# A change to a kernel

A Trainium2 kernel in Tile. Each change is traced through the code before it is run; then its result is given, and at the end why.

## The reference

~~~python
import jax, jax.numpy as jnp
from jax import lax
import numpy as np
D_MODEL = 1024
BATCH = 1
SEQ = 1024
DEPTH = 1
N_HEADS = 8
HEAD_DIM = 64
ATTN_WIDTH = N_HEADS * HEAD_DIM
N_IDX_HEADS = 8
IDX_DIM = 64
TOPK_MAX = 256
Q_BLOCK = 128
CONV_CH = 512
CONV_KERNEL = 31
D_FF = -(-8 * D_MODEL // (3 * 256)) * 256
PLE_DIM = 256
EPS = 1e-6
IN_SIZES = (ATTN_WIDTH, ATTN_WIDTH, ATTN_WIDTH, N_IDX_HEADS * IDX_DIM, IDX_DIM,
            N_IDX_HEADS, 2 * CONV_CH, D_MODEL, D_MODEL)
IN_WIDTH = sum(IN_SIZES)
kernel_name = "hybrid_dsa_conformer_gated_block"
def _split_points():
    pts, acc = [], 0
    for s in IN_SIZES[:-1]:
        acc += s
        pts.append(acc)
    return pts
def rms_norm(x, g):
    xf = x.astype(jnp.float32)
    y = xf * lax.rsqrt(jnp.mean(xf * xf, axis=-1, keepdims=True) + EPS)
    return (y * g.astype(jnp.float32)).astype(x.dtype)
def layer_norm(x, g, b):
    xf = x.astype(jnp.float32)
    mu = jnp.mean(xf, axis=-1, keepdims=True)
    var = jnp.mean(jnp.square(xf - mu), axis=-1, keepdims=True)
    y = (xf - mu) * lax.rsqrt(var + EPS)
    return (y * g.astype(jnp.float32) + b.astype(jnp.float32)).astype(x.dtype)
def dsa_attention(q, k, v, qi, ki, wi, topk):
    B, S, H, D = q.shape
    nb = S // Q_BLOCK
    key_pos = jnp.arange(S)
    q = q * (D ** -0.5)
    wi = wi * (N_IDX_HEADS ** -0.5)
    def block(n):
        t0 = n * Q_BLOCK
        qb = lax.dynamic_slice_in_dim(q, t0, Q_BLOCK, axis=1)
        qib = lax.dynamic_slice_in_dim(qi, t0, Q_BLOCK, axis=1)
        wib = lax.dynamic_slice_in_dim(wi, t0, Q_BLOCK, axis=1)
        qpos = t0 + jnp.arange(Q_BLOCK)
        causal = key_pos[None, :] <= qpos[:, None]
        rel = jax.nn.relu(jnp.einsum('bqhd,bsd->bqhs', qib, ki).astype(jnp.float32)
                          * (IDX_DIM ** -0.5))
        score = jnp.einsum('bqhs,bqh->bqs', rel, wib.astype(jnp.float32))
        score = jnp.where(causal[None], score, -jnp.inf)
        _, idx = lax.top_k(score, topk)
        ksel = jax.vmap(lambda kb, ib: kb[ib])(k, idx)
        vsel = jax.vmap(lambda vb, ib: vb[ib])(v, idx)
        logits = jnp.einsum('bqhd,bqkhd->bqhk', qb, ksel).astype(jnp.float32)
        valid = idx <= qpos[None, :, None]
        logits = jnp.where(valid[:, :, None, :], logits, -jnp.inf)
        probs = jax.nn.softmax(logits, axis=-1).astype(v.dtype)
        return jnp.einsum('bqhk,bqkhd->bqhd', probs, vsel)
    out = lax.map(block, jnp.arange(nb))
    return out.transpose(1, 0, 2, 3, 4).reshape(B, S, H * D)
def conformer_conv(u, conv_w, conv_b, ln_g, ln_b):
    a, g = jnp.split(u, 2, axis=-1)
    glu = a * jax.nn.sigmoid(g)
    y = lax.conv_general_dilated(
        glu, conv_w.astype(glu.dtype), window_strides=(1,),
        padding=[(CONV_KERNEL - 1, 0)],
        dimension_numbers=('NWC', 'WIO', 'NWC'),
        feature_group_count=CONV_CH)
    y = y + conv_b
    y = layer_norm(y, ln_g, ln_b)
    return jax.nn.silu(y)
def setup_inputs(seed: int = 0) -> dict:
    key = jax.random.key(seed)
    ks = jax.random.split(key, 24)
    f32 = jnp.float32
    def nrm(k, shape, fan_in):
        return jax.random.normal(k, shape, f32) * (fan_in ** -0.5)
    def gain(k, shape):
        return 1.0 + 0.01 * jax.random.normal(k, shape, f32)
    L = DEPTH
    return {
        "x": jax.random.normal(ks[0], (BATCH, SEQ, D_MODEL), f32),
        "p": jax.random.normal(ks[1], (DEPTH, BATCH, SEQ, PLE_DIM), f32),
        "g_mix": gain(ks[2], (L, D_MODEL)),
        "w_in": nrm(ks[3], (L, D_MODEL, IN_WIDTH), D_MODEL),
        "g_q": gain(ks[4], (L, HEAD_DIM)),
        "g_k": gain(ks[5], (L, HEAD_DIM)),
        "conv_w": nrm(ks[6], (L, CONV_KERNEL, 1, CONV_CH), CONV_KERNEL),
        "conv_b": 0.01 * jax.random.normal(ks[7], (L, CONV_CH), f32),
        "conv_ln_g": gain(ks[8], (L, CONV_CH)),
        "conv_ln_b": 0.01 * jax.random.normal(ks[9], (L, CONV_CH), f32),
        "w_attn_o": nrm(ks[10], (L, ATTN_WIDTH, D_MODEL), ATTN_WIDTH),
        "w_conv_o": nrm(ks[11], (L, CONV_CH, D_MODEL), CONV_CH),
        "w_out": nrm(ks[12], (L, D_MODEL, D_MODEL), D_MODEL),
        "g_ffn": gain(ks[13], (L, D_MODEL)),
        "w_ffn_gate": nrm(ks[14], (L, D_MODEL, D_FF), D_MODEL),
        "w_ffn_up": nrm(ks[15], (L, D_MODEL, D_FF), D_MODEL),
        "w_ffn_down": nrm(ks[16], (L, D_FF, D_MODEL), D_FF),
        "g_ple": gain(ks[17], (L, D_MODEL)),
        "w_ple_gate": nrm(ks[18], (L, D_MODEL, D_MODEL), D_MODEL),
        "w_ple_proj": nrm(ks[19], (L, PLE_DIM, D_MODEL), PLE_DIM),
    }
def reference(x, p, g_mix, w_in, g_q, g_k, conv_w, conv_b, conv_ln_g, conv_ln_b,
              w_attn_o, w_conv_o, w_out, g_ffn, w_ffn_gate, w_ffn_up, w_ffn_down,
              g_ple, w_ple_gate, w_ple_proj):
    B, S, _ = x.shape
    topk = min(TOPK_MAX, S // 4)
    pts = _split_points()
    for i in range(DEPTH):
        h = rms_norm(x, g_mix[i])
        proj = h @ w_in[i]
        q, k, v, qi, ki, wi, conv_in, gate_a, gate_c = jnp.split(proj, pts, axis=-1)
        q = rms_norm(q.reshape(B, S, N_HEADS, HEAD_DIM), g_q[i])
        k = rms_norm(k.reshape(B, S, N_HEADS, HEAD_DIM), g_k[i])
        v = v.reshape(B, S, N_HEADS, HEAD_DIM)
        qi = qi.reshape(B, S, N_IDX_HEADS, IDX_DIM)
        attn = dsa_attention(q, k, v, qi, ki, wi, topk)
        conv = conformer_conv(conv_in, conv_w[i], conv_b[i],
                              conv_ln_g[i], conv_ln_b[i])
        merged = (jax.nn.sigmoid(gate_a) * (attn @ w_attn_o[i])
                  + jax.nn.sigmoid(gate_c) * (conv @ w_conv_o[i]))
        x = x + merged @ w_out[i]
        hf = rms_norm(x, g_ffn[i])
        x = x + (jax.nn.silu(hf @ w_ffn_gate[i]) * (hf @ w_ffn_up[i])) @ w_ffn_down[i]
        hp = rms_norm(x, g_ple[i])
        x = x + jax.nn.sigmoid(hp @ w_ple_gate[i]) * (p[i] @ w_ple_proj[i])
    return x
_first_inputs = setup_inputs
def setup_inputs(seed=0):
    import zlib
    import numpy as np
    out = dict(_first_inputs(seed))
    spreads = {}
    factors = {}
    for name, (base, spread) in spreads.items():
        noise = np.random.default_rng([zlib.crc32(name.encode()), seed]).standard_normal(out[name].shape)
        drawn = base * np.exp(spread * noise) if base else spread * noise
        out[name] = __import__('jax').numpy.asarray(drawn.astype(out[name].dtype))
    for name, factor in factors.items():
        out[name] = (out[name] * factor).astype(out[name].dtype)
    return out
_narrow_inputs = setup_inputs
def setup_inputs(seed=0):
    out = dict(_narrow_inputs(seed))
    wider = {'g_mix': 9.93,
     'g_q': 12.0,
     'g_k': 12.0,
     'conv_b': 9.81,
     'conv_ln_g': 12.0,
     'conv_ln_b': 12.0,
     'g_ffn': 9.35,
     'g_ple': 12.0}
    for name, times in wider.items():
        mean = out[name].mean()
        out[name] = (mean + times * (out[name] - mean)).astype(out[name].dtype)
    return out
_drawn_inputs = setup_inputs
def setup_inputs(seed=0):
    import zlib
    import numpy as np
    out = dict(_drawn_inputs(seed))
    spreads = {}
    factors = {'g_q': 7.135, 'g_k': 6.148, 'g_ple': 3.017}
    for name, (base, spread) in spreads.items():
        noise = np.random.default_rng([zlib.crc32(name.encode()), seed]).standard_normal(out[name].shape)
        drawn = base * np.exp(spread * noise) if base else spread * noise
        out[name] = __import__('jax').numpy.asarray(drawn.astype(out[name].dtype))
    for name, factor in factors.items():
        out[name] = (out[name] * factor).astype(out[name].dtype)
    return out
~~~

## The kernel

This version passes the check below. Parts that the changes do not touch are left out, as marked.

~~~python
from contextlib import ExitStack
import numpy as np
import concourse.bacc as bacc
import concourse.bass as bass
import concourse.tile as tile
from concourse import mybir
from concourse._compat import with_exitstack
from concourse.bass_utils import run_bass_kernel_spmd
from concourse.masks import make_identity
F32 = mybir.dt.float32
FR = mybir.dt.float32r
BF16 = mybir.dt.bfloat16
F16 = mybir.dt.float16
I32 = mybir.dt.int32
AF = mybir.ActivationFunctionType
ALU = mybir.AluOpType
PSUM = bass.MemoryType.PSUM
DRAM = bass.MemoryType.DRAM
P = 128
S = 1024
D = 1024
H = 512
NH = 8
HD = 64
CC = 512
TAPS = 31
TOPK = 256
EPS = 1e-6
BIG = 3.0e38
NEG = -1.0e30
PSCALE = 4096.0
UNITS = 38
WBUFS = 3
RAWS = 2
SQ_N = (2, 2, 2, 2, 0, 0, 0, 0)
IX1 = (0, 0, 1, 1, 1, 1, 1, 1)
IXT = (0, 2, 2, 2, 2, 2, 3, 3)
MIX = 'iitci' * 8
C_T1, C_T2, C_C = (2, 2, 2), (0, 1, 1), (0, 4, 4)
G_C = (3, 4) * 8
K_T1, K_T2, K_C, K_D = (3, 50, 50, 50), (1, 1, 2, 50), (3, 3, 3, 3), (5, 5, 5, 5)
V_C, V_D, V_NORM = (3, 4, 4, 60), (4, 6, 6, 60), (0, 0, 0, 1)
FILL = (2, 2, 2, 2, 2, 1, 1, 1)
CHUNKS = ((0, 1), (2, 3, 4, 5), (6, 7, 8, 9), (10, 11, 12, 13), (14, 15, 16, 17), (18, 19, 20, 21))
DOWN = [0, 2, 6, 10, 14, 18]
V_MIX, V_FFN, V_PLE = 0, 8, 16
V_GQ, V_GK = 24, 25
V_CB, V_LG, V_LB = 26, 30, 34
V_CW = 38
V_N = 38 + 4 * TAPS
@with_exitstack
def tile_layer(ctx: ExitStack, tc: tile.TileContext, A, out):
    nc = tc.nc
    pe, dve, act, pool, sp = nc.tensor, nc.vector, nc.scalar, nc.gpsimd, nc.sync
    cp = ctx.enter_context(tc.tile_pool(name="const", bufs=1))
    up = ctx.enter_context(tc.tile_pool(name="units", bufs=UNITS))
    wp = ctx.enter_context(tc.tile_pool(name="weights", bufs=WBUFS))
    gp = ctx.enter_context(tc.tile_pool(name="psg", bufs=2, space=PSUM))
    mp = ctx.enter_context(tc.tile_pool(name="psm", bufs=3, space=PSUM))
    fp = ctx.enter_context(tc.tile_pool(name="psf", bufs=1, space=PSUM))
    dp = ctx.enter_context(tc.tile_pool(name="spill", bufs=1, space=DRAM))
    cnt = [0]
    def nm(s):
        cnt[0] += 1
        return f"{s}_{cnt[0]}"
    def U(name="u", dt=F32, shape=(P, S)):
        return up.tile(list(shape), dt, tag="u", name=nm(name))
    def C(shape, dt=F32, name="c"):
        n = nm(name)
        return cp.tile(list(shape), dt, tag=n, name=n)
    def PG():
        return gp.tile([P, S], F32, tag="g", name=nm("g"))
    def PM(shape=(P, 512)):
        return mp.tile(list(shape), F32, tag="m", name=nm("m"))
# ... lines 75 to 77 left out
    ones = C((P, 1), name="ones")
    pool.memset(ones, 1.0)
    mhalf = C((P, 64), name="mhalf")
    pool.memset(mhalf, -0.5)
    headsel = C((P, 2), name="headsel")
    pool.memset(headsel, 0.0)
    for u in range(2):
        pool.memset(headsel[64 * u:64 * u + 64, u:u + 1], 1.0)
    def pump(gen, k=1):
        for _ in range(k):
            next(gen, None)
    def chain(*gens):
        for g in gens:
            yield from g
    def mv(dst, src):
        sp.dma_start(dst.bitcast(F32), src.bitcast(F32))
    def vec(c):
        return vecs[:, c:c + 1]
    def load_w(src):
        n = src.shape[-1]
        raw = wp.tile([P, S], F32, tag="raw", name=nm("raw"), bufs=RAWS)[:, :n]
        sp.dma_start(raw, src)
        return raw
    def split_w(raw, lo_eng):
        n = raw.shape[-1]
        hi = wp.tile([P, S], FR, tag="whi", name=nm("whi"))[:, :n]
        lo = wp.tile([P, S], FR, tag="wlo", name=nm("wlo"))[:, :n]
        act.activation(hi, raw, AF.Copy)
        lo_eng.tensor_tensor(lo, raw, hi.bitcast(F32), op=ALU.subtract)
        return hi, lo
    HV = [slice(0, 512), slice(512, 1024)]
    plan, loaded, made = [], [], []
    def want(name, i=None, eng=None):
        plan.append((name, i, eng or pool))
    def load(n):
        while len(loaded) < min(n, len(plan)):
            n_, i_, _ = plan[len(loaded)]
            loaded.append(load_w(A[n_] if i_ is None else A[n_][i_]))
    def stage(n):
        while len(made) < min(n, len(plan)):
            load(len(made) + 1)
            made.append(split_w(loaded[len(made)], plan[len(made)][2]))
    def weights(name, i=None, ahead=2):
        at_ = weights.at
        assert plan[at_][:2] == (name, i), (plan[at_], name, i)
        stage(at_ + ahead)
        load(at_ + ahead + 1)
        weights.at += 1
        t = made[at_]
        made[at_] = None
        return t
    weights.at = 0
    def split_x(hi, lo, x, lo_eng=None):
        act.activation(hi, x, AF.Copy)
        (lo_eng or dve).tensor_tensor(lo, x, hi.bitcast(F32), op=ALU.subtract)
    def gemm(groups, W, X, k0=0, k1=None, fill=None, per=()):
        K = len(W)
        for k in range(k0, K if k1 is None else k1):
            if fill is not None:
                pump(fill, per[k])
            for t, (wi, xi) in enumerate(((0, 0), (0, 1), (1, 0))):
                for ps, sl in groups:
                    pe.matmul(ps, lhsT=W[k][wi], rhs=X[k][xi][:, sl],
                              start=(k == 0 and t == 0), stop=(k == K - 1 and t == 2))
    def halves(ps):
        return [(ps[:, 0:512], slice(0, 512)), (ps[:, 512:1024], slice(512, 1024))]
    def wk(wt, K, off=0, width=P, stride=P):
        return [(wt[0][:, off + k * stride: off + k * stride + width],
                 wt[1][:, off + k * stride: off + k * stride + width]) for k in range(K)]
    def rstd_of(sumsq_ps, scale, width):
        ms = up.tile([P, 64], F32, tag="s64", name=nm("ms"), bufs=4)[:, :width]
        dve.tensor_scalar(ms, sumsq_ps, scale, EPS, op0=ALU.mult, op1=ALU.add)
        r = up.tile([P, 64], F32, tag="s64", name=nm("r"), bufs=4)[:, :width]
        pool.tensor_tensor(r, ms, mhalf[:, :width], op=ALU.pow)
        return r
    def colsum(x, tbs):
        ps = PM()
        for i, tb in enumerate(tbs):
            pe.matmul(ps[:, i:i + 1], lhsT=x[:, tb * P:(tb + 1) * P], rhs=ones,
                      start=True, stop=True)
        return ps[:, :len(tbs)]
    def replicate(r, n):
        reps = []
        for h in range(0, n, 4):
            ps = PM()
            for i in range(4):
                pe.transpose(ps[:, i * P:(i + 1) * P], r[:, h + i:h + i + 1].to_broadcast([P, P]), ident)
            reps.append(ps)
        return reps
    def accum_sq(ss, x, sl):
        sq = U("sq")
        act.activation(sq[:, sl], x[:, sl], AF.Square)
        if ss[0] is None:
            ss[0] = sq
        else:
            dve.tensor_tensor(ss[0][:, sl], ss[0][:, sl], sq[:, sl], op=ALU.add)
    def rms_stats(acc, hs):
        tbs = list(range(hs[0] * 4, hs[-1] * 4 + 4))
        return rstd_of(colsum(acc, tbs), 1.0 / D, len(tbs))
    def rms_apply(xs, gcol, hs, HI, LO, r):
        sl = slice(hs[0] * 512, hs[-1] * 512 + 512)
        rep = replicate(r, 4 * len(hs))
        h, prev = None, None
        for k in range(len(xs) + 1):
            if k < len(xs):
                h = U("h")
                for r_, hf in zip(rep, hs):
                    s_ = HV[hf]
                    dve.scalar_tensor_tensor(h[:, s_], xs[k][:, s_], vec(gcol + k), r_, op0=ALU.mult, op1=ALU.mult)
            if prev is not None:
                split_x(HI[k - 1][:, sl], LO[k - 1][:, sl], prev[:, sl], pool if k % 2 else dve)
            prev = h
            yield
    for i in range(2):
        want("w_pp", i, pool if i else dve)
    want("w_kiwi")
    for i in range(4):
        want("w_qi", i)
    for i in range(4):
        want("w_ca", i)
        want("w_cg", i)
    for n in range(8):
        want("w_ga", n)
        want("w_gc", n)
    for name in ("w_k", "w_v", "w_q", "w_co", "w_ao"):
        for i in range(4):
            want(name, i, dve if name in ("w_q", "w_v") else pool)
    for i in range(16):
        want("w_out", i % 8, dve)
    for ci, fs in enumerate(CHUNKS):
        for f in fs * (2 if ci == 0 else 1):
            want("w_fg", f, dve)
            want("w_fu", f, dve)
        for i in list(range(len(fs))) * (2 if ci == len(CHUNKS) - 1 else 1):
            want("w_fd", DOWN[ci] + i, dve)
    for i in range(16):
        want("w_pg", i % 8, dve)
    xs = []
    spill_pw = []
# ... lines 217 to 222 left out
    def x_loads(n):
        for _ in range(n):
            t = U("x")
            sp.dma_start(t, A["xT"][len(xs)])
            xs.append(t)
    def pw_block(n, pT, then):
        ps = PG()
        wt = wk(ppw[n // 4], 2, off=(n % 4) * 256)
        if n:
            gemm(halves(ps), wt, pT)
        else:
            for h in halves(ps):
                gemm([h], wt, pT)
        then()
        o = U("pw")
        if n in (1, 3):
            dve.tensor_copy(o, ps)
        else:
            act.activation(o, ps, AF.Copy)
        d = dp.tile([P, S], F32, tag=f"pw{n}", name=nm("pw"))
        sp.dma_start(d, o)
        spill_pw.append(d)
    def start():
        pin = [[U("p")[:, 0:512] for _ in range(2)] for _ in HV]
        ws = [slice(0, 256), slice(256, 1024)]
        raws = [U("pw"), wp.tile([P, S], F32, tag="raw", name=nm("raw"), bufs=RAWS)]
        for i in range(2):
            sp.dma_start(pin[i][0], A["pT"][0][:, HV[i]])
            sp.dma_start(raws[i][:, ws[i]], A["w_pp"][0][:, ws[i]])
            sp.dma_start(pin[i][1], A["pT"][1][:, HV[i]])
        loaded.append(None)
        x_loads(4)
        load(2)
# ... lines 256 to 258 left out
        whi, wlo = (wp.tile([P, S], FR, tag=t, name=nm(t)) for t in ("whi", "wlo"))
        made.append((whi, wlo))
        pT = [(U("phi", FR), U("plo", FR)) for _ in range(2)]
        for i, sl in enumerate(HV):
            split_x(whi[:, ws[i]], wlo[:, ws[i]], raws[i][:, ws[i]])
            for k in range(2):
                split_x(pT[k][0][:, sl], pT[k][1][:, sl], pin[i][k], pool if i else dve)
        ppw.append(weights("w_pp", 0, 1))
        acc = [None]
        sqs = list(xs)
        def between(n):
            if n == 2:
                stage(2)
            for _ in range(SQ_N[n]):
                accum_sq(acc, sqs.pop(0), slice(0, S))
        for n in range(8):
            if n == 4:
                ppw.append(weights("w_pp", 1, 1))
            pw_block(n, pT, lambda: between(n))
            if n == 4:
                r0 = rms_stats(acc[0], (0, 1))
                dve.tensor_tensor(gqk, vec(V_GQ), vec(V_GK), op=ALU.mult)
            if n == 5:
                stage(3)
# ... lines 283 to 288 left out
            if n >= 5:
                pump(ap_)
        return ap_
    kih = U("kih", FR)
    kil = U("kil", FR)
    wiT = U("wiT")
    def first_blocks(ap_):
# ... lines 296 to 301 left out
        for k in range(8):
            if k == 5:
                stage(5)
                load(6)
            pump(ap_, 1 if k < 7 else 9)
            if k < 5:
                gemm(gk, wk_, hT, k, k + 1)
                gemm(qi_groups(pq), wk(wq, 8), hT, k, k + 1)
        gemm(gk, wk_, hT, 5)
        act.activation(kih[0:64], ps[0:64], AF.Copy)
        dve.tensor_tensor(kil[0:64], ps[0:64], kih[0:64].bitcast(F32), op=ALU.subtract)
        mv(kih[64:128], kih[0:64])
# ... lines 314 to 317 left out
    def qi_groups(ps):
        return [(ps[:, 0, 0:384], slice(256, 640)), (ps[:, 1, 0:384], slice(640, 1024))]
    def qi_out(j, ps):
        hi, lo = U("qih", FR), U("qil", FR)
        hv = hi[:, 0:768].rearrange("p (a b) -> p a b", a=2)
        lv = lo[:, 0:768].rearrange("p (a b) -> p a b", a=2)
        act.activation(hv, ps[:, :, 0:384], AF.Copy)
        dve.tensor_tensor(lv, ps[:, :, 0:384], hv.bitcast(F32), op=ALU.subtract)
        for u in range(2):
            q = qis[2 * j + u]
            rows = slice(64 * u, 64 * u + 64)
            mv(q[0:64, 0:768], hi[rows, 0:768])
            mv(q[64:128, 0:768], lo[rows, 0:768])
    keep = C((P, P), name="keep")
    pool.memset(keep, BIG)
    pool.affine_select(out=keep, in_=keep, pattern=[[-1, P]], compare_op=ALU.is_ge,
                       fill=-BIG, base=0, channel_multiplier=1)
    bias = {b: C((P, P * (b + 1)), BF16, name="bias") for b in range(8)}
    for b in range(2):
        pool.memset(bias[b], 0.0)
        blk = bias[b][:, P * b: P * b + P]
        pool.affine_select(out=blk, in_=blk, pattern=[[-1, P]], compare_op=ALU.is_ge,
                           fill=NEG, base=0, channel_multiplier=1)
    YB = list(range(2, 8))
    yt = {}
    for bs in ((7,), (6,), (5,), (4, 2), (3,)):
        t = U("Y")
        at_ = 0
        for b in bs:
            yt[b] = t[:, at_:at_ + P * (b + 1)]
            at_ += P * (b + 1)
    def ysl(b):
        return yt[b]
    def spans(n):
        n = max(n, 256)
        return (1, n) if n <= 512 else (2, n // 2)
    def view(ps, n):
        a, w = spans(n)
        return ps.rearrange("p (a b) -> p a b", a=2)[:, 0:a, 0:w]
    def idx_head(b, h):
        n = P * (b + 1)
        a, w = spans(n)
        for i in range(a):
            ks = slice(i * w, (i + 1) * w)
            ps = PM()[:, :w]
            for t, kk in enumerate((kih, kil)):
                pe.matmul(ps, lhsT=qis[h][:, P * b - 256: P * b - 128], rhs=kk[:, ks], start=(t == 0), stop=(t == 1))
            y = ysl(b)[:, ks]
            rel = U("rel")[:, :w]
            act.activation(rel, ps, AF.Relu, scale=HD ** -0.5)
            if h == 0:
                dve.tensor_scalar(y, rel, wi[:, b, 0:1], None, op0=ALU.mult)
            else:
                dve.scalar_tensor_tensor(y, rel, wi[:, b, h:h + 1], y, op0=ALU.mult, op1=ALU.add)
        if h == NH - 1:
            d = ysl(b)[:, P * b:]
            dve.tensor_tensor(d, d, keep, op=ALU.min)
    def idx_scores(bs, hs):
        for h in hs:
            for b in bs:
                idx_head(b, h)
                yield
    ix1 = [idx_scores((7, 6, 5), (2 * j, 2 * j + 1)) for j in range(4)]
    ix2 = idx_scores((4, 3, 2), range(NH))
    qis = [U("qis", FR) for _ in range(NH)]
    def qi_block(j):
        wt = weights("w_qi", j)
        ps = PG().rearrange("p (a b) -> p a b", a=2)
        gemm(qi_groups(ps), wk(wt, 8), hT, fill=ix1[j - 2] if j > 1 else None, per=IX1)
        if j == 1:
            pw = PM()
            for tb in range(8):
                pe.transpose(pw[:, tb * 8:tb * 8 + 8], wiT[0:8, tb * P:(tb + 1) * P], ident[0:8, 0:8])
            dve.tensor_scalar(wi.rearrange("p a b -> p (a b)"), pw[:, 0:64], float(NH) ** -0.5, None, op0=ALU.mult)
        qi_out(j, ps)
    junk = C((P, S), BF16, name="junk")
    gteq = C((P, 2 * S), BF16, name="gteq")
    def topk(YB):
        nb = len(YB)
        cn = C((P, nb), name="cn")
        sg = C((P, nb), name="sg")
        kk = C((P, nb), name="kk")
        nv = C((P, nb), name="nv")
        cur = C((P, nb), name="cur")
        tr = C((P, nb), name="tr")
        tk = C((P, nb), name="tk")
        for i, b in enumerate(YB):
            pool.memset(nv[:, i:i + 1], float(P * (b + 1) - 2 * TOPK + 1))
        pool.memset(cur, 0.0)
        for i, b in enumerate(YB):
            dve.tensor_scalar(junk[:, :P * (b + 1)], ysl(b), 0.0, 0.0, op0=ALU.is_ge, op1=ALU.add,
                              accum_out=cn[:, i:i + 1])
        dve.tensor_scalar(tr, cn, float(TOPK), None, op0=ALU.is_ge)
        dve.tensor_scalar(sg, tr, 2.0, -1.0, op0=ALU.mult, op1=ALU.add)
        dve.tensor_tensor(kk, tr, nv, op=ALU.mult)
        dve.tensor_scalar(kk, kk, float(TOPK), None, op0=ALU.add)
        for i, b in enumerate(YB):
            dve.tensor_scalar(ysl(b), ysl(b), sg[:, i:i + 1], None, op0=ALU.mult)
        yield
        for bit in range(30, -1, -1):
            dve.tensor_scalar(tr.bitcast(I32), cur.bitcast(I32), 1 << bit, None, op0=ALU.bitwise_or)
            for i, b in enumerate(YB):
                dve.tensor_scalar(junk[:, :P * (b + 1)], ysl(b), tr[:, i:i + 1], 0.0, op0=ALU.is_lt, op1=ALU.add,
                                  accum_out=cn[:, i:i + 1])
            dve.tensor_tensor(tk, cn, kk, op=ALU.is_lt)
            dve.tensor_tensor(tk, tk, tr, op=ALU.mult)
            dve.tensor_tensor(cur, cur, tk, op=ALU.max)
            yield
        dve.tensor_tensor(cur, cur, sg, op=ALU.mult)
        for i, b in enumerate(YB):
            n = P * (b + 1)
            dve.tensor_scalar(ysl(b), ysl(b), sg[:, i:i + 1], None, op0=ALU.mult)
            gt, eq = gteq[:, :n], gteq[:, S:S + n]
            dve.tensor_scalar(gt, ysl(b), cur[:, i:i + 1], 0.0, op0=ALU.is_gt, op1=ALU.add,
                              accum_out=cn[:, i:i + 1])
            dve.tensor_scalar(kk[:, i:i + 1], cn[:, i:i + 1], -1.0, float(TOPK), op0=ALU.mult, op1=ALU.add)
            dve.tensor_scalar(eq, ysl(b), cur[:, i:i + 1], None, op0=ALU.is_equal)
            pre = junk.bitcast(F16)[:, :n]
            dve.tensor_tensor_scan(pre, eq, eq, 0.0, op0=ALU.add, op1=ALU.bypass)
            dve.scalar_tensor_tensor(eq, pre, kk[:, i:i + 1], eq, op0=ALU.is_le, op1=ALU.mult)
            dve.scalar_tensor_tensor(eq, eq, -1.0, gt, op0=ALU.add, op1=ALU.add)
            dve.tensor_scalar(bias[b], eq, -NEG, None, op0=ALU.mult)
            yield
    glu = []
    cain = {}
    def conv_a(j, fill=None, per=()):
        wa = weights("w_ca", j)
        ps = PG()
        gemm(halves(ps), wk(wa, 8), hT, fill=fill, per=per)
        a = U("ca")
        act.activation(a, ps, AF.Copy)
        cain[j] = a
    def conv_g(j, fill=None, per=()):
        wg = weights("w_cg", j)
        ps = PG()
        gemm(halves(ps), wk(wg, 8), hT, fill=fill, per=per)
        s = U("cs")
        act.activation(s, ps, AF.Sigmoid)
        g = U("glu")
        pool.tensor_tensor(g, cain.pop(j), s, op=ALU.mult)
        glu.append(g)
    cacc = {}
    def tap(j, i):
        sh = TAPS - 1 - i
        return glu[j][:, :S - sh], slice(sh, S), vec(V_CW + j * TAPS + i)
    def conv_taps(j, taps):
        acc = U("cacc")
        cacc[j] = acc
        act.activation(acc, glu[j], AF.Identity, scale=tap(j, TAPS - 1)[2], bias=vec(V_CB + j))
        for i in taps:
            g, sl, w = tap(j, i)
            pr = U("cp")
            act.activation(pr[:, sl], g, AF.Copy, scale=w)
            pool.tensor_tensor(acc[:, sl], acc[:, sl], pr[:, sl], op=ALU.add)
            yield
    def conv_norm():
        ys = [cacc[j] for j in range(4)]
        t1, t2 = U("t1"), U("t2")
        dve.tensor_tensor(t1, ys[0], ys[1], op=ALU.add)
        dve.tensor_tensor(t2, ys[2], ys[3], op=ALU.add)
        dve.tensor_tensor(t1, t1, t2, op=ALU.add)
        yield
        cs = colsum(t1, range(8))
        mu = up.tile([P, 64], F32, tag="s64", name=nm("mu"), bufs=4)[:, :8]
        dve.tensor_scalar(mu, cs, 1.0 / CC, None, op0=ALU.mult)
        yield
        rep = replicate(mu, 8)
        acc = [None]
        for j in range(4):
            for sl, r_ in zip(HV, rep):
                dve.tensor_tensor(ys[j][:, sl], ys[j][:, sl], r_, op=ALU.subtract)
            accum_sq(acc, ys[j], slice(0, S))
        yield
        r = rstd_of(colsum(acc[0], range(8)), 1.0 / CC, 8)
        yield
        rep = replicate(r, 8)
        for j in range(4):
            for sl, r_ in zip(HV, rep):
                dve.tensor_tensor(ys[j][:, sl], ys[j][:, sl], r_, op=ALU.mult)
        for j in range(4):
            act.activation(ys[j], ys[j], AF.Silu, scale=vec(V_LG + j), bias=vec(V_LB + j))
            hi, lo = U("chi", FR), U("clo", FR)
            dve.tensor_copy(hi, ys[j])
            pool.tensor_tensor(lo, ys[j], hi.bitcast(F32), op=ALU.subtract)
            cT.append((hi, lo))
    cT = []
    VW = 2 + 3 * HD
    vall = []
    def v_block(j):
        wt = weights("w_v", j)
        ps = PG()
        gemm(halves(ps), wk(wt, 8), hT)
        vt = U("vt")
        act.activation(vt, ps, AF.Copy)
        return vt
    def v_turn(j, vt):
        pt = PG()
        for tb in range(8):
            pe.transpose(pt[:, tb * P:(tb + 1) * P], vt[:, tb * P:(tb + 1) * P], ident)
        pv = pt.rearrange("p (t h c) -> p t h c", t=8, h=2)
        r = U("vr")
        rv = r.rearrange("p (t h c) -> p t h c", t=8, h=2)
        for u in range(2):
            vv = U("vall", BF16, (P, 8, VW))
            pool.memset(vv[:, :, 0:2], 1.0)
            parts = [vv[:, :, 2 + 64 * i: 66 + 64 * i] for i in range(3)]
            act.activation(parts[0], pv[:, :, u], AF.Copy)
            dve.tensor_tensor(rv[:, :, u], pv[:, :, u], parts[0], op=ALU.subtract)
            act.activation(parts[1], rv[:, :, u], AF.Copy)
            dve.tensor_tensor(parts[2], rv[:, :, u], parts[1], op=ALU.subtract)
            vall.append(vv)
    spill_g = {}
    def gate_block(which, n):
        wt = weights("w_gc" if which else "w_ga", n)
        ps = PG()
        gemm(halves(ps), wk(wt, 8), hT)
        s = U("sg")
        act.activation(s, ps, AF.Sigmoid)
        d = dp.tile([P, S], F32, tag=f"sg{which}{n}", name=nm("sgd"))
        sp.dma_start(d, s)
        spill_g[which, n] = d
    qd, kd = [], []
    def to_dram(hi, lo, dst, name):
        ds = []
        for t, part in ((hi, "h"), (lo, "l")):
            tag = nm(name + part)
            d = dp.tile([P, S], FR, tag=tag, name=tag)
            mv(d, t)
            ds.append(d)
        dst.append(ds)
    rq, nrq = [], []
    def qk_gemm(which, j):
        wt = weights("w_k" if which else "w_q", j)
        ps = PG()
        gemm(halves(ps), wk(wt, 8), hT)
        sq = U("sq")
        act.activation(sq, ps, AF.Square)
        if which:
            o = U("k")
            act.activation(o, ps, AF.Copy, scale=gqk)
            return sq, o
        hi, lo = U("qh", FR), U("ql", FR)
        split_x(hi, lo, ps)
        to_dram(hi, lo, qd, "qd")
        return sq, None
    def qk_stats(sq):
        st = PM()
        for tb in range(8):
            pe.matmul(st[:, 2 * tb:2 * tb + 2], lhsT=sq[:, tb * P:(tb + 1) * P], rhs=headsel, start=True, stop=True)
        return rstd_of(st[:, 0:16], 1.0 / HD, 16)
    def q_scales(r):
        for dst, sign in ((rq, 1.0), (nrq, -1.0)):
            t = up.tile([P, 16], F32, tag="rq", name=nm("rq"), bufs=8)
            dve.tensor_scalar(t, r, sign * HD ** -0.5, None, op0=ALU.mult)
            dst.append(t)
    def k_stats(sq, o):
        r = qk_stats(sq)
        rb = U("rb")
        act.activation(rb.rearrange("p (t h c) -> p t h c", t=8, h=2),
                       r.rearrange("p (t h) -> p t h", t=8).unsqueeze(3).to_broadcast([P, 8, 2, HD]), AF.Copy)
        return o, rb
    def k_norm(o, rb):
        for hf, sl in enumerate(HV):
            rp = PM()
            for tb in range(4):
                c = hf * 512 + tb * P
                pe.transpose(rp[:, tb * P:(tb + 1) * P], rb[:, c:c + P], ident)
            dve.tensor_tensor(o[:, sl], o[:, sl], rp, op=ALU.mult)
        hi, lo = U("kh", FR), U("kl", FR)
        split_x(hi, lo, o)
        to_dram(hi, lo, kd, "kd")
    aT = []
    stk = {}
    def att_prep(j):
        (qh, ql), (kh, kl) = qd[j], kd[j]
        for u in range(2):
            rows = slice(64 * u, 64 * u + 64)
            a, b0, b1 = U("qst", FR), U("kst", FR), U("kst", FR)
            mv(a[0:64], qh[rows])
            mv(a[64:128], ql[rows])
            for o in (0, 64):
                mv(b0[o:o + 64], kh[rows])
                mv(b1[o:o + 64], kl[rows])
            stk[2 * j + u] = a, b0, b1
    avs = {}
    class Unit:
        def __init__(self, j, b):
            self.j, self.b, self.n = j, b, P * (b + 1)
            self.a, self.w = spans(self.n)
            self.mx = up.tile([P, 2], F32, tag="s2", name=nm("mx"), bufs=12)
            self.nmx = up.tile([P, 2], F32, tag="s2", name=nm("nmx"), bufs=12)
            self.lg, self.pt, self.o = [None, None], [None, None], None
# ... lines 610 to 624 left out
        def negmax(self):
            dve.tensor_tensor(self.nmx, self.mx, nrq[self.j][:, 2 * self.b:2 * self.b + 2], op=ALU.mult)
        def exp(self, u):
            h = 2 * self.b + u
            lg = self.lg[u][:, :self.n]
            act.activation(lg, lg, AF.Exp, scale=rq[self.j][:, h:h + 1], bias=self.nmx[:, u:u + 1])
# ... lines 631 to 644 left out
        def values(self, u):
            if u == 0:
                self.o = PM()
            hi, lo = self.pt[u]
            oo = self.o[:, u * VW:(u + 1) * VW]
            for kb in range(self.b + 1):
                vv = vall[2 * self.j + u][:, kb]
                pe.matmul(oo, lhsT=hi[:, kb * P:(kb + 1) * P], rhs=vv, start=(kb == 0), stop=False)
                pe.matmul(oo[:, 0:130], lhsT=lo[:, kb * P:(kb + 1) * P], rhs=vv[:, 0:130],
                          start=False, stop=(kb == self.b))
            self.pt[u] = None
        def finish(self):
# ... lines 657 to 661 left out
            rc = up.tile([P, 2], F32, tag="s2", name=nm("rc"), bufs=12)
            dve.reciprocal(rc, o2[:, :, 0])
            sm = up.tile([P, 2, 3, HD], F32, tag="osum", name=nm("osum"), bufs=2)
            for u in range(2):
                act.activation(sm[:, u], o2[:, u, 2:VW].rearrange("p (i c) -> p i c", i=3), AF.Copy,
                               scale=rc[:, u:u + 1])
            pool.tensor_tensor(sm[:, :, 1], sm[:, :, 1], sm[:, :, 2], op=ALU.add)
            pool.tensor_tensor(avv[:, self.b], sm[:, :, 0], sm[:, :, 1], op=ALU.add)
    def att_turn(j, half):
        av = avs[j]
        if len(aT) == j:
            aT.append((U("ahi", FR), U("alo", FR)))
        ps = PM()
        for i in range(4):
            c = half * 512 + i * P
            pe.transpose(ps[:, i * P:(i + 1) * P], av[:, c:c + P], ident)
        return j, half, ps
    def att_split(j, half, ps):
        hi, lo = (t[:, HV[half]] for t in aT[j])
        dve.tensor_copy(hi, ps)
        dve.tensor_tensor(lo, ps, hi.bitcast(F32), op=ALU.subtract)
    spill_c = {}
    def co_blocks():
        def fetch(n):
            g = U("scl")
            sp.dma_start(g, spill_g[1, n])
            return g
        nxt = fetch(0)
        for n2 in range(4):
            wt = weights("w_co", n2)
            for i in range(2):
                n = 2 * n2 + i
                g = nxt
                d = dp.tile([P, S], F32, tag=f"cg{n}", name=nm("cgd"))
                for sl in HV:
                    ps = fp.tile([P, 512], F32, tag="f", name=nm("f"))
                    for k in range(4):
                        gemm([(ps, sl)], wk(wt, 4, off=512 * i), cT, k, k + 1)
                        if k == 3:
                            dve.tensor_tensor(g[:, sl], g[:, sl], ps, op=ALU.mult)
                        if sl == HV[1] and k == 0 and n < 7:
                            nxt = fetch(n + 1)
                        yield
                sp.dma_start(d, g)
                spill_c[n] = d
    ct = chain(*(conv_taps(j, range(TAPS - 1)) for j in range(3)))
    def conv_rest():
        acc = cacc[3] = U("cacc")
        act.activation(acc, glu[3], AF.Identity, scale=tap(3, TAPS - 1)[2], bias=vec(V_CB + 3))
        for i in range(TAPS - 1):
            g, sl, w = tap(3, i)
            dve.scalar_tensor_tensor(acc[:, sl], g, w, acc[:, sl], op0=ALU.mult, op1=ALU.add)
            yield
    cd = conv_rest()
    cn_ = conv_norm()
    t1 = topk([7, 6, 5])
    t2 = topk([4, 3, 2])
    def mixed():
        for c in MIX:
            pump({"i": ix2, "t": t1, "c": ct}[c])
            yield
    ixt = mixed()
    with tc.manual_schedule():
        first_blocks(start())
        for j in range(1, 4):
            qi_block(j)
        conv_a(0, ix1[2], IX1)
        conv_g(0, ix1[3], IX1)
        for n, f in ((1, conv_a), (2, conv_g), (3, conv_a)):
            f((n + 1) // 2, ixt, IXT)
        pump(ixt, 60)
    for n, f in enumerate((conv_g, conv_a, conv_g)):
        f((n + 1) // 2 + 2)
        pump(t1, C_T1[n])
        pump(t2, C_T2[n])
        pump(ct, C_C[n])
    for n in range(16):
        gate_block(n % 2, n // 2)
        pump(t1, 2)
        pump(t2, 2)
        pump(ct, G_C[n])
    xk, rk = {}, {}
    def k_step(i):
        if i in xk:
            rk[i] = k_stats(*xk.pop(i))
        if i - 1 in rk:
            k_norm(*rk.pop(i - 1))
    for i in range(4):
        xk[i] = qk_gemm(1, i)
        pump(t1, K_T1[i])
        k_step(i - 1)
        pump(t2, K_T2[i])
        pump(ct, K_C[i])
        pump(cd, K_D[i])
    vt = {}
    for i in range(4):
        vt[i] = v_block(i)
        k_step(3 + i)
        if i:
            v_turn(i - 1, vt.pop(i - 1))
        pump(ct, V_C[i])
        pump(cd, V_D[i])
        pump(cn_, V_NORM[i])
    xq = {}
    for i in range(4):
        xq[i] = qk_gemm(0, i)
        if i == 0:
            pump(cn_)
            v_turn(3, vt.pop(3))
        else:
            q_scales(qk_stats(xq.pop(i - 1)[0]))
        if i == 2:
            att_prep(0)
        pump(cn_)
    co = co_blocks()
    todo = [(j, b) for j in range(4) for b in (range(7, -1, -1) if j % 2 == 0 else range(8))]
    N = len(todo)
    un = {}
    with tc.manual_schedule():
        for i in range(-2, N + 1):
            new, nxt, cur, old = None, un.get(i + 1), un.get(i), un.pop(i - 1, None)
            if i + 2 < N:
                new = un[i + 2] = Unit(*todo[i + 2])
# ... lines 785 to 788 left out
            if i % 8 == 2 and i < 24:
                att_prep(i // 8 + 1)
            fill = FILL[cur.b] if 0 <= i < N else 0
            for u in range(2):
                if new:
                    new.scores(u)
                if u < fill:
                    pump(co)
                if 0 <= i < N:
                    cur.turn(u)
                if old:
                    old.values(u)
                if nxt:
                    nxt.exp(u)
                if u + 2 < fill:
                    pump(co)
            if new:
                new.negmax()
            if old:
                old.finish()
            if i > 4 and i % 4 == 1:
                j, odd = (i - 5) // 8, (i - 5) % 8 // 4
                att_split(*att_turn(j, (1 - odd) if j % 2 == 0 else odd))
    pump(co, 64)
    att_split(*att_turn(3, 1))
    mhi, mlo, sg_, cg_ = [], [], {}, {}
    def merge_load(n):
        sg_[n], cg_[n] = U("sal"), U("cgl")
        sp.dma_start(sg_[n], spill_g[0, n])
        sp.dma_start(cg_[n], spill_c[n])
    for n in range(2):
        merge_load(n)
    for n2 in range(4):
        wt = weights("w_ao", n2)
        for i in range(2):
            n = 2 * n2 + i
# ... lines 825 to 843 left out
    class Norm:
        def __init__(self, gcol, HI, LO):
            self.gcol, self.HI, self.LO = gcol, HI, LO
            self.acc, self.r = [None], None
        def square(self, n, sl):
            accum_sq(self.acc, x2[n], sl)
        def stats(self, hf):
            self.r = rms_stats(self.acc[0], (hf,))
        def apply(self, hf):
            pump(rms_apply(x2, self.gcol, (hf,), self.HI, self.LO, self.r), 99)
    nf = [Norm(V_FFN, fhi, flo) for _ in range(2)]
    for hf in range(2):
        for n in range(8):
# ... lines 857 to 863 left out
            if hf and n == 1:
                nf[0].apply(0)
    def gate_up(f, hs, hi, lo, then=(), eng=None):
        sl = slice(hs[0] * 512, hs[-1] * 512 + 512)
        pss = []
# ... lines 869 to 916 left out
        sl = HV[hf]
# ... lines 918 to 936 left out
def _blocks(w, cols):
    K, N = w.shape
    w = w.reshape(K // P, P, N // cols, cols)
    return np.ascontiguousarray(w.transpose(2, 1, 0, 3)).reshape(N // cols, P, (K // P) * cols)
def _pairs(b, m):
    n = b.shape[0]
    return np.ascontiguousarray(b.reshape(n // m, m, P, -1).transpose(0, 2, 1, 3)).reshape(n // m, P, -1)
# ... lines 944 to 967 left out
    def cols(v):
        return v.reshape(-1, P).T
# ... lines 970 to 977 left out
def kernel(**inputs):
    nc = bacc.Bacc("TRN2", target_bir_lowering=False, num_devices=1)
    arr = arrays(inputs)
    aps = {k: nc.dram_tensor(k, v.shape, mybir.dt.from_np(v.dtype), kind="ExternalInput").ap() for k, v in arr.items()}
    out = nc.dram_tensor("out_0_dram", (8, P, S), F32, kind="ExternalOutput").ap()
    with tile.TileContext(nc, schedule_with_timeline_sim=True) as tc:
        tile_layer(tc, aps, out)
    r = run_bass_kernel_spmd(nc, [arr], core_ids=[0])
    o = r.results[0]["out_0_dram"]
    return np.ascontiguousarray(o.reshape(D, S).T).reshape(1, S, D)
~~~

## The check

Each version is built for the chip and then run in the instruction-level simulator with its race detector on. The run must end, and the outputs must be finite and agree with the reference within bounds. A version can fail by a data race, a semaphore race, a deadlock, NaN or inf, wrong values, a read of memory that it has not written, or a refusal by the build. The simulator fills memory that was never written with NaN and refuses most reads of bytes that still belong to an earlier tile. Tile gives a tile its slot at its first write; tiles of one tag take their slots in the order in which the code first writes them, while other ready work may be reordered; a deadlock over slots is found when the kernel is built.

## Change 1, to the kernel above

~~~diff
--- before.py
+++ after.py
@@ -28,18 +28,19 @@
 EPS = 1e-6
 BIG = 3.0e38
 NEG = -1.0e30
+MASKED, TOP = 1.5e38, 2.0 ** 126
 PSCALE = 4096.0
-UNITS = 38
+UNITS = 37
 WBUFS = 3
 RAWS = 2
 SQ_N = (2, 2, 2, 2, 0, 0, 0, 0)
 IX1 = (0, 0, 1, 1, 1, 1, 1, 1)
 IXT = (0, 2, 2, 2, 2, 2, 3, 3)
 MIX = 'iitci' * 8
-C_T1, C_T2, C_C = (2, 2, 2), (0, 1, 1), (0, 4, 4)
-G_C = (3, 4) * 8
-K_T1, K_T2, K_C, K_D = (3, 50, 50, 50), (1, 1, 2, 50), (3, 3, 3, 3), (5, 5, 5, 5)
-V_C, V_D, V_NORM = (3, 4, 4, 60), (4, 6, 6, 60), (0, 0, 0, 1)
+T_C, C_C = (8, 8, 8), (4, 5, 5)
+T_G, G_C = 8, (4,) * 16
+T_K, K_C = 20, (5, 5, 5, 5)
+V_C, V_NORM = (8, 50, 50, 50), (0, 0, 0, 1)
 FILL = (2, 2, 2, 2, 2, 1, 1, 1)
 CHUNKS = ((0, 1), (2, 3, 4, 5), (6, 7, 8, 9), (10, 11, 12, 13), (14, 15, 16, 17), (18, 19, 20, 21))
 DOWN = [0, 2, 6, 10, 14, 18]
@@ -108,7 +109,7 @@
     HV = [slice(0, 512), slice(512, 1024)]
     plan, loaded, made = [], [], []
     def want(name, i=None, eng=None):
-        plan.append((name, i, eng or pool))
+        plan.append((name, i, eng or dve))
     def load(n):
         while len(loaded) < min(n, len(plan)):
             n_, i_, _ = plan[len(loaded)]
@@ -189,7 +190,7 @@
             prev = h
             yield
     for i in range(2):
-        want("w_pp", i, pool if i else dve)
+        want("w_pp", i)
     want("w_kiwi")
     for i in range(4):
         want("w_qi", i)
@@ -201,7 +202,7 @@
         want("w_gc", n)
     for name in ("w_k", "w_v", "w_q", "w_co", "w_ao"):
         for i in range(4):
-            want(name, i, dve if name in ("w_q", "w_v") else pool)
+            want(name, i, pool if name in ("w_co", "w_ao") else dve)
     for i in range(16):
         want("w_out", i % 8, dve)
     for ci, fs in enumerate(CHUNKS):
@@ -329,9 +330,9 @@
             mv(q[0:64, 0:768], hi[rows, 0:768])
             mv(q[64:128, 0:768], lo[rows, 0:768])
     keep = C((P, P), name="keep")
-    pool.memset(keep, BIG)
+    pool.memset(keep, MASKED)
     pool.affine_select(out=keep, in_=keep, pattern=[[-1, P]], compare_op=ALU.is_ge,
-                       fill=-BIG, base=0, channel_multiplier=1)
+                       fill=-MASKED, base=0, channel_multiplier=1)
     bias = {b: C((P, P * (b + 1)), BF16, name="bias") for b in range(8)}
     for b in range(2):
         pool.memset(bias[b], 0.0)
@@ -391,52 +392,64 @@
             dve.tensor_scalar(wi.rearrange("p a b -> p (a b)"), pw[:, 0:64], float(NH) ** -0.5, None, op0=ALU.mult)
         qi_out(j, ps)
     junk = C((P, S), BF16, name="junk")
+    junka = C((P, S), BF16, name="junka")
     gteq = C((P, 2 * S), BF16, name="gteq")
-    def topk(YB):
-        nb = len(YB)
-        cn = C((P, nb), name="cn")
-        sg = C((P, nb), name="sg")
-        kk = C((P, nb), name="kk")
-        nv = C((P, nb), name="nv")
-        cur = C((P, nb), name="cur")
-        tr = C((P, nb), name="tr")
-        tk = C((P, nb), name="tk")
-        for i, b in enumerate(YB):
-            pool.memset(nv[:, i:i + 1], float(P * (b + 1) - 2 * TOPK + 1))
-        pool.memset(cur, 0.0)
-        for i, b in enumerate(YB):
-            dve.tensor_scalar(junk[:, :P * (b + 1)], ysl(b), 0.0, 0.0, op0=ALU.is_ge, op1=ALU.add,
-                              accum_out=cn[:, i:i + 1])
-        dve.tensor_scalar(tr, cn, float(TOPK), None, op0=ALU.is_ge)
-        dve.tensor_scalar(sg, tr, 2.0, -1.0, op0=ALU.mult, op1=ALU.add)
-        dve.tensor_tensor(kk, tr, nv, op=ALU.mult)
-        dve.tensor_scalar(kk, kk, float(TOPK), None, op0=ALU.add)
-        for i, b in enumerate(YB):
-            dve.tensor_scalar(ysl(b), ysl(b), sg[:, i:i + 1], None, op0=ALU.mult)
-        yield
-        for bit in range(30, -1, -1):
-            dve.tensor_scalar(tr.bitcast(I32), cur.bitcast(I32), 1 << bit, None, op0=ALU.bitwise_or)
-            for i, b in enumerate(YB):
-                dve.tensor_scalar(junk[:, :P * (b + 1)], ysl(b), tr[:, i:i + 1], 0.0, op0=ALU.is_lt, op1=ALU.add,
-                                  accum_out=cn[:, i:i + 1])
-            dve.tensor_tensor(tk, cn, kk, op=ALU.is_lt)
-            dve.tensor_tensor(tk, tk, tr, op=ALU.mult)
-            dve.tensor_tensor(cur, cur, tk, op=ALU.max)
-            yield
-        dve.tensor_tensor(cur, cur, sg, op=ALU.mult)
-        for i, b in enumerate(YB):
-            n = P * (b + 1)
-            dve.tensor_scalar(ysl(b), ysl(b), sg[:, i:i + 1], None, op0=ALU.mult)
+    class Search:
+        def __init__(self, b):
+            self.b, self.n = b, P * (b + 1)
+            self.cn, self.sg, self.k2, self.kk, self.cur, self.tr, self.tk, self.base = (
+                C((P, 1), name=n) for n in ("cn", "sg", "k2", "kk", "cur", "tr", "tk", "base"))
+            pool.memset(self.cur, 0.0)
+        def signs(self):
+            y, n = ysl(self.b), self.n
+            dve.tensor_scalar(junk[:, :n], y, 0.0, 0.0, op0=ALU.is_ge, op1=ALU.add, accum_out=self.cn)
+            dve.tensor_scalar(self.tr, self.cn, float(TOPK), None, op0=ALU.is_ge)
+            dve.tensor_scalar(self.sg, self.tr, 2.0, -1.0, op0=ALU.mult, op1=ALU.add)
+            dve.tensor_scalar(y, y, self.sg, None, op0=ALU.mult)
+            dve.tensor_scalar(self.kk, self.tr, float(n - 2 * TOPK + 1), float(TOPK), op0=ALU.mult, op1=ALU.add)
+            dve.tensor_scalar(self.k2, self.kk, 2.0, float(-2 - n), op0=ALU.mult, op1=ALU.add)
+        def bit(self, i):
+            if i == 0:
+                pool.memset(self.tr, 2.0 ** -126)
+            elif i <= 8:
+                pool.tensor_scalar(self.tr, self.cur, 2.0 ** (128 >> (i - 1)), TOP, op0=ALU.mult, op1=ALU.min)
+            else:
+                if i == 9:
+                    pool.tensor_copy(self.base, self.cur)
+                pool.tensor_scalar(self.tr, self.base, 2.0 ** (8 - i), self.cur, op0=ALU.mult, op1=ALU.add)
+            act.activation(junka[:, :self.n], ysl(self.b), AF.Sign, scale=-1.0, bias=self.tr, accum_out=self.cn)
+            pool.tensor_scalar(self.tk, self.cn, self.k2, self.tr, op0=ALU.is_le, op1=ALU.mult)
+            pool.tensor_scalar(self.cur, self.cur, self.tk, None, op0=ALU.max)
+        def settle(self):
+            dve.tensor_scalar(junk[:, :self.n], ysl(self.b), self.cur, 0.0, op0=ALU.is_le, op1=ALU.add,
+                              accum_out=self.cn)
+            dve.tensor_scalar(self.tk, self.cn, self.kk, 0.75 * 2.0 ** -23, op0=ALU.is_lt, op1=ALU.mult)
+            dve.scalar_tensor_tensor(self.cur, self.cur, self.tk, self.cur, op0=ALU.mult, op1=ALU.add)
+            dve.tensor_scalar(self.cur, self.cur, self.sg, None, op0=ALU.mult)
+        def mask(self):
+            b, n = self.b, self.n
+            dve.tensor_scalar(ysl(b), ysl(b), self.sg, None, op0=ALU.mult)
             gt, eq = gteq[:, :n], gteq[:, S:S + n]
-            dve.tensor_scalar(gt, ysl(b), cur[:, i:i + 1], 0.0, op0=ALU.is_gt, op1=ALU.add,
-                              accum_out=cn[:, i:i + 1])
-            dve.tensor_scalar(kk[:, i:i + 1], cn[:, i:i + 1], -1.0, float(TOPK), op0=ALU.mult, op1=ALU.add)
-            dve.tensor_scalar(eq, ysl(b), cur[:, i:i + 1], None, op0=ALU.is_equal)
+            dve.tensor_scalar(gt, ysl(b), self.cur, 0.0, op0=ALU.is_gt, op1=ALU.add, accum_out=self.cn)
+            dve.tensor_scalar(self.kk, self.cn, -1.0, float(TOPK), op0=ALU.mult, op1=ALU.add)
+            dve.tensor_scalar(eq, ysl(b), self.cur, None, op0=ALU.is_equal)
             pre = junk.bitcast(F16)[:, :n]
             dve.tensor_tensor_scan(pre, eq, eq, 0.0, op0=ALU.add, op1=ALU.bypass)
-            dve.scalar_tensor_tensor(eq, pre, kk[:, i:i + 1], eq, op0=ALU.is_le, op1=ALU.mult)
+            dve.scalar_tensor_tensor(eq, pre, self.kk, eq, op0=ALU.is_le, op1=ALU.mult)
             dve.scalar_tensor_tensor(eq, eq, -1.0, gt, op0=ALU.add, op1=ALU.add)
             dve.tensor_scalar(bias[b], eq, -NEG, None, op0=ALU.mult)
+    def searches(bs):
+        ss = [Search(b) for b in bs]
+        for s in ss:
+            s.signs()
+            yield
+        for i in range(32):
+            for s in ss:
+                s.bit(i)
+                yield
+        for s in ss:
+            s.settle()
+            s.mask()
             yield
     glu = []
     cain = {}
@@ -466,9 +479,7 @@
         act.activation(acc, glu[j], AF.Identity, scale=tap(j, TAPS - 1)[2], bias=vec(V_CB + j))
         for i in taps:
             g, sl, w = tap(j, i)
-            pr = U("cp")
-            act.activation(pr[:, sl], g, AF.Copy, scale=w)
-            pool.tensor_tensor(acc[:, sl], acc[:, sl], pr[:, sl], op=ALU.add)
+            dve.scalar_tensor_tensor(acc[:, sl], g, w, acc[:, sl], op0=ALU.mult, op1=ALU.add)
             yield
     def conv_norm():
         ys = [cacc[j] for j in range(4)]
@@ -704,18 +715,15 @@
                         yield
                 sp.dma_start(d, g)
                 spill_c[n] = d
-    ct = chain(*(conv_taps(j, range(TAPS - 1)) for j in range(3)))
-    def conv_rest():
-        acc = cacc[3] = U("cacc")
-        act.activation(acc, glu[3], AF.Identity, scale=tap(3, TAPS - 1)[2], bias=vec(V_CB + 3))
-        for i in range(TAPS - 1):
-            g, sl, w = tap(3, i)
-            dve.scalar_tensor_tensor(acc[:, sl], g, w, acc[:, sl], op0=ALU.mult, op1=ALU.add)
-            yield
-    cd = conv_rest()
+    ct = chain(*(conv_taps(j, range(TAPS - 1)) for j in range(4)))
     cn_ = conv_norm()
-    t1 = topk([7, 6, 5])
-    t2 = topk([4, 3, 2])
+    t1, t2 = searches((7, 6, 5)), searches((4, 3, 2))
+    def both():
+        while True:
+            for t in (t1, t2):
+                next(t, None)
+                yield
+    tk_ = both()
     def mixed():
         for c in MIX:
             pump({"i": ix2, "t": t1, "c": ct}[c])
@@ -732,13 +740,11 @@
         pump(ixt, 60)
     for n, f in enumerate((conv_g, conv_a, conv_g)):
         f((n + 1) // 2 + 2)
-        pump(t1, C_T1[n])
-        pump(t2, C_T2[n])
+        pump(tk_, T_C[n])
         pump(ct, C_C[n])
     for n in range(16):
         gate_block(n % 2, n // 2)
-        pump(t1, 2)
-        pump(t2, 2)
+        pump(tk_, T_G)
         pump(ct, G_C[n])
     xk, rk = {}, {}
     def k_step(i):
@@ -748,11 +754,9 @@
             k_norm(*rk.pop(i - 1))
     for i in range(4):
         xk[i] = qk_gemm(1, i)
-        pump(t1, K_T1[i])
+        pump(tk_, T_K)
         k_step(i - 1)
-        pump(t2, K_T2[i])
         pump(ct, K_C[i])
-        pump(cd, K_D[i])
     vt = {}
     for i in range(4):
         vt[i] = v_block(i)
@@ -760,7 +764,6 @@
         if i:
             v_turn(i - 1, vt.pop(i - 1))
         pump(ct, V_C[i])
-        pump(cd, V_D[i])
         pump(cn_, V_NORM[i])
     xq = {}
     for i in range(4):
~~~

### Trace

1. The diff, in order.
- Constants: `MASKED`, `TOP` added; `UNITS` 38 to 37; pump tables replaced.
- `want` defaults to `dve`; the `w_pp` 1, `w_kiwi`, `w_qi`, conv, gate and `w_k` lows move to DVE.
- `keep` uses ±1.5e38.
- `topk` becomes `Search`/`searches`: new `junka`, eight [P,1] tiles per block, counting on ACT, updates on Pool.
- `conv_taps` uses one DVE op per tap; `cp` tiles and `conv_rest` go.
- `ct` covers j = 0..3; `both()` alternates `t1` and `t2`; pump calls change.

2. Space. One unit slot leaves: −4096 B. `junka` adds 2048 B. Small tiles go from 14 to 48; at 32 B each that is +1088 B. Net −960 B, so the const and unit pools together shrink.

3. Does 37 slots starve the first manual region? At `conv_g(1)` the live units are at most hT 16, kih/kil 2, qis 8, Y 5, glu0, cacc0, ca1: 34. `cs` makes at most 35 and `glu` 36, leaving at least one for `rel`. At `conv_a(2)`: at most 31 + glu0, glu1, cacc0, ca2 = 35, leaving at least two for `rel`. The `cp` tile that used the former extra slot is gone. Parts of `start` and `first_blocks` are left out, but the printed tiles there (8 x, 16 hT, few temporaries) stay below this. No cycle follows from printed lines.

4. In the q phase, `att_prep(0)` takes 6 slots and the last `conv_norm` part 8 more, beside vall 8, hT 16 and cacc 4. That exceeds both 37 and 38 if hT stays. The phase is outside `manual_schedule`; the matmuls of `qk_gemm(0, 3)` write only PSUM, so they can run ahead and release hT. After that 22 to 26 units are live. The missing slot does not decide this.

5. Do the generators finish? `searches` yields 3 + 32·3 + 3 = 102 times. `mixed` gives `t1` 8. `tk_` is pumped 24 + 128 + 80 = 232 times, 116 each; `t1` needs 94 and `t2` 102. All `bias[b]` are written before attention. `ct` needs 120: 8 + 14 + 64 + 20 = 106, then 8 and 50 in the v loop. The pump of `ct` precedes the first `cn_` pump at i = 3, so all four `cacc` are complete.

6. Are scores ready? `IX1` sums to 6, matching 3 blocks by 2 heads, so `ix1` is consumed before `mixed` pumps `t1`. `MIX` holds 24 'i', equal to `ix2`'s 24 yields, and `pump(ixt, 60)` drains them before `tk_` starts `t2`. `glu[3]` is made by the third C-loop call, well before tap 91. These orders hold.

7. Count algebra. Sign(tr − y) sums to 2L + E − n, with L below and E equal. `k2 = 2·kk − 2 − n`, so acceptance means L + E/2 ≤ kk − 1. For E = 0 this is the old L < kk. For a single exact hit with L = kk − 1 it rejects; the search ends one step below and `settle` counts `is_le` < kk and adds 0.75·2^-23 of `cur`, between 0.75 and 1.5 ulp, which rounds to one ulp. With cur just below 1.0 the sum rounds to 1.0. With ties of two or more, either branch ends at the value. The rule is sound.

8. Engines and operands. `junka` is ACT-only SBUF; `cn` is written by ACT and read by Pool; `tr`, `cur`, `tk` are SBUF, so Pool may touch them. Tile orders these. The pointer scalars are fp32 both. Scale and bias on ACT precede the function with one rounding, so the sign of tr − y is kept. Masked: 1.5e38 + 2^126 = 2.35e38, finite.

9. The trial values. i = 0: tr = 2^-126. i = 8: factor 2^(128>>7) = 2. i = 9: base·2^-1 + cur. i = 31: base·2^-23 + cur. Twenty-three mantissa trials: complete. i = 1: factor `2.0 ** (128 >> 0)` = 2^128 = 3.4028237e38. The largest fp32 is just below 2^128, so as an fp32 immediate this becomes infinity. The Trainium skill's page on DVE scalar operands says immediates there are fp32; for Pool the Trainium skill does not say, but its page on GPSIMD says the ordinary elementwise path computes in fp32.

10. Does infinity hurt? If `cur` = 2^-126, the product is inf and `min` with `TOP` gives 2^126, which is rejected. The remaining factors sum to 127 exponents, reaching thresholds just under 4. Scores are sums of eight relu products with weights scaled by 8^-0.5, of order one, so thresholds under 4 are expected. That path survives.

11. If `cur` = 0 after i = 0, the product is 0·inf = NaN. Can `cur` be 0? Yes, when the 256th score is exactly zero. A key whose eight relu outputs are all 0 has score exactly 0, about one in 256 keys. For n = 1024 that is about four keys per row; over 768 searched rows a threshold falling on that group is expected in a few. Then i = 0 has L + E/2 above kk − 1, since zeros count as below 2^-126, and `cur` stays 0.

12. Following that row: `min(NaN, TOP)` stays NaN unless the minimum drops it. ACT then reads a NaN `tr` as its bias. If `min` drops NaN, tr = `TOP`, is rejected, and the row ends correctly at 0. If the immediate is kept wider than fp32, tr = 0 and all is well. The printed lines do not settle which holds.

13. Remaining places. Moving lows to DVE keeps formula and operands. The tap op matches `conv_rest`'s form, with slices `[:, :S-sh]` against `slice(sh, S)` of equal width. `junk` as F16 is used by DVE alone.

14. Forecast: schedules, slots, counts and ordering close. The one exposed place is the factor 2^128 at i = 1, outside fp32, meeting a `cur` of 0 in the few rows whose threshold is exactly zero. The likelier outcome is NaN on the way; a pass remains possible through the handling of the constant or of `min`.

Verdict before the run: it produces NaN or inf (chance of passing: 46 in 100).

### Result

The version passed the check. It also gave the right result on a Trainium2 chip.

## Why change 1 passed

A near version produced NaN or inf:

~~~text
NonfiniteError: dt.float32@Y_36_131_set:[[1024, 128], [1, 1024]]_scaled_and_biased has 6494 nonfinite elements, 4.95452880859375%
~~~

From that version to this one:

~~~diff
--- before.py
+++ after.py
@@ -29,5 +29,5 @@
 BIG = 3.0e38
 NEG = -1.0e30
-FMAX = float(np.finfo(np.float32).max)
+MASKED, TOP = 1.5e38, 2.0 ** 126
 PSCALE = 4096.0
 UNITS = 37
@@ -331,7 +331,7 @@
             mv(q[64:128, 0:768], lo[rows, 0:768])
     keep = C((P, P), name="keep")
-    pool.memset(keep, BIG)
+    pool.memset(keep, MASKED)
     pool.affine_select(out=keep, in_=keep, pattern=[[-1, P]], compare_op=ALU.is_ge,
-                       fill=-BIG, base=0, channel_multiplier=1)
+                       fill=-MASKED, base=0, channel_multiplier=1)
     bias = {b: C((P, P * (b + 1)), BF16, name="bias") for b in range(8)}
     for b in range(2):
@@ -413,5 +413,5 @@
                 pool.memset(self.tr, 2.0 ** -126)
             elif i <= 8:
-                pool.tensor_scalar(self.tr, self.cur, 2.0 ** (128 >> (i - 1)), FMAX, op0=ALU.mult, op1=ALU.min)
+                pool.tensor_scalar(self.tr, self.cur, 2.0 ** (128 >> (i - 1)), TOP, op0=ALU.mult, op1=ALU.min)
             else:
                 if i == 9:
~~~

The easiest place to break is the ACT count `act.activation(junka[:, :self.n], ysl(self.b), AF.Sign, scale=-1.0, bias=self.tr, ...)`. It forms tr − y before Sign. ACT's fp32 scale-and-bias comes from the Trainium skill's ScalarE page; the values come from the code.

In a row with sign +1, a masked y is −`MASKED`. The worst sum is 1.5e38 + 2^126, about 2.35e38, below the fp32 maximum of about 3.40e38. `MASKED, TOP = 1.5e38, 2.0 ** 126` keeps it finite.

The near version had ±3.0e38 and a cap of `FMAX`, so the same sum overflows. The message names exactly this intermediate, `scaled_and_biased`, on a Y tile 1024 wide, which is block 7. Its diagonal block has 8128 masked elements; 6494 bad ones fit rows of sign +1, since sign −1 rows give −3.0e38 + `FMAX`, which is finite. That row split is likely, not printed.

The trial reaches the cap likely at i = 1, where the factor 2^128 acts as infinity in fp32. With an exact factor, 2^-126 · 2^128 would be 4 and the near version would hardly overflow. The smaller cap changes no decision for thresholds below 4: `TOP` is rejected there, as `FMAX` would be.

The check and the chip run both came out right.

The trace in hindsight. Step 14 and the verdict went wrong: they took the open path of steps 11 and 12 as the likelier outcome. Step 8 had already closed the real risk with "1.5e38 + 2^126 = 2.35e38, finite". Step 11 then built NaN from 0 · inf at `2.0 ** (128 >> (i - 1))`, and the verdict rested on it although step 12 admitted that the printed lines do not say what `min` does with NaN.

Two things were assumed: that some row reaches i = 1 with `cur` equal to 0, and that NaN passes `min(..., TOP)`. The one-in-256 figure was an estimate, not a count. The passing run shows that at least one did not happen; which one is not run. The near message names a sum on ACT, and so does not show a NaN from this product.

Step 9's reading of the factor as infinity is supported by the near run. Weighing an undecided rule against a sum that closes should have kept the forecast at a pass. The other counts hold on recounting: 102 yields, 116 pumps each, 120 taps and −960 B.

To carry over. When a search moves to ACT as Sign(scale·y + bias), add the largest mask magnitude to the largest trial and compare with the fp32 maximum. Do not rest a failure verdict on how `min` treats NaN when nothing printed settles it.
